# A change to a kernel

A Trainium2 kernel in Tile for eight cores. Each change is traced through the code before it is run; then its result is given, and at the end why.

## The inputs

From the reference program:

~~~python
D_MODEL = 2048
BATCH = 1
SEQ = 256
DEPTH = 1
D_SSM = 1024
SSM_GROUP = 16
N_SSM_GROUPS = D_SSM // SSM_GROUP
SSM_STATE = 64
DT_MIN = 1e-3
DT_MAX = 1e-1
N_HEADS = 8
HEAD_DIM = 128
D_ATT = N_HEADS * HEAD_DIM
Q_BLOCK = 128
N_BRANCHES = 2
D_IN_PROJ = D_SSM + 3 * D_ATT + N_BRANCHES * D_MODEL
N_EXPERT_GROUPS = 4
EXPERTS_PER_GROUP = 8
N_EXPERTS = N_EXPERT_GROUPS * EXPERTS_PER_GROUP
TOP_K_IN_GROUP = 2
D_FF_EXPERT = 512
EPS = 1e-6
kernel_name = "hybrid_s5_stickbreaking_hmoe_block"
~~~

## The kernel

This version passes the check below. Lines that stand in the diff are not repeated here, as marked.

~~~python
from concourse import mybir
import concourse.bass as bass
from concourse.kernels.custom_comms.mesh import tile_mesh_allgather_device, tile_mesh_alltoall_device
ACT = mybir.ActivationFunctionType
ALU = mybir.AluOpType
AX = mybir.AxisListType
f32, bf, f16 = mybir.dt.float32, mybir.dt.bfloat16, mybir.dt.float16
u32 = mybir.dt.uint32
G8 = [list(range(8))]
C8 = ("core_a", "core_b", "hbm")
EPS = 1e-6
MAGIC = 12582912.0
TWO_PI = 6.283185
CAP = 64
DEPTH = 4
def input_shard_spec():
    return {
        "lambda_re": (None, C8, None), "lambda_im": (None, C8, None), "log_dt": (None, C8),
        "ssm_b_re": (None, C8, None, None), "ssm_b_im": (None, C8, None, None),
        "ssm_c_re": (None, C8, None, None), "ssm_c_im": (None, C8, None, None),
        "ssm_d": (None, C8), "w_glu": (None, None, C8),
        "w_branch_ssm": (None, None, C8), "w_branch_att": (None, None, C8), "w_out": (None, None, C8),
        "router_group_w": (None, C8, None), "router_expert_w": (None, C8, None),
        "expert_w_gate": (None, C8, None, None), "expert_w_up": (None, C8, None, None),
        "expert_w_down": (None, C8, None, None),
    }
def kernel(tc, ins, outs):
    with tc.manual_schedule():
        body(tc, ins, outs)
def body(tc, ins, outs):
# ... lines 31 to 46 stand in the diff
    def tt(o, a, b, op, eng=None):
# ... lines 48 to 60 stand in the diff
        if len(flight) >= DEPTH:
            tc.add_manual_dep(i.ins, flight[-DEPTH].ins.name, SYNC, reason="depth")
        flight.append(i)
        return i
    def small(name, shape, src, eng=P):
# ... lines 66 to 87 stand in the diff
        tl = tile(name, [128, 16, w], bf, tag)
        for h in range(2):
            src = w_in[1024 * h:1024 * h + 1024, bass.ds(pid * w + base, w)]
            big(out=tl[:, 8 * h:8 * h + 8, :], in_=src.rearrange("(j p) c -> p j c", p=128))
        return tl
    wu = load_win("wu", 0, 128)
    wq = load_win("wq", 1024, 128)
    wk = load_win("wk", 2048, 128)
    wv = load_win("wv", 3072, 128)
    def rowload(name, src, kt, w, step, tag=None):
        tl = tile(name, [128, kt, w], bf, tag)
        s_ = src.rearrange("(j p) c -> p j c", p=128)
# ... lines 100 to 107 stand in the diff
    wo = rowload("wo", ins["w_out"][0], 16, 256, 4)
    GU = ("expert_w_gate", "expert_w_up")
    def load_gu(e, tags):
        per = 32 // len(tags)
        got = []
        for n, tg_ in enumerate(tags):
            c, k0 = divmod(n * per, 16)
            tl = tile(f"gu{e}_{n}", [128, per, 512], bf, tg_)
            src = ins[GU[c]][0, e].rearrange("(j p) c -> p j c", p=128)
            for h in range(0, per, 2):
                big(out=tl[:, h:h + 2, :], in_=src[:, k0 + h:k0 + h + 2, :])
# ... lines 119 to 139 stand in the diff
    onesf = tile("onesf", [128, 128])
    P.memset(onesf[:], 1.0)
    def t4(name):
        return tile(name, [128, 4])
    lr, li, dt, a0, mag, fr, frt = (t4(n) for n in ("lr", "li", "dt", "a0", "mag", "fr", "frt"))
    V.tensor_copy(out=lr[:], in_=lrb[:])
    V.tensor_copy(out=li[:], in_=lib[:])
    S.activation(out=dt[:], in_=ldt_b[:], func=ACT.Exp)
    tt(a0[:], lr[:], dt[:], ALU.mult)
    S.activation(out=mag[:], in_=a0[:], func=ACT.Exp)
    V.scalar_tensor_tensor(out=fr[:], in0=li[:], scalar=1.0 / 6.283185307179586, in1=dt[:], op0=ALU.mult, op1=ALU.mult)
    def wrap(dst, src, tmp):
        V.tensor_scalar(out=tmp, in0=src, scalar1=MAGIC, scalar2=None, op0=ALU.add)
        V.tensor_scalar(out=tmp, in0=tmp, scalar1=MAGIC, scalar2=None, op0=ALU.subtract)
        V.tensor_tensor(out=dst, in0=src, in1=tmp, op=ALU.subtract)
    wrap(fr[:], fr[:], frt[:])
    sc1 = tile("sc1", [128, 2, 4])
    den, t1, t2, cr, ci, ar, ai = (t4(n) for n in ("den", "t1", "t2", "cr", "ci", "ar", "ai"))
    fa = t4("fa")
    S.activation(out=fa[:], in_=fr[:], func=ACT.Abs)
    S.activation(out=sc1[:, 0, :], in_=fr[:], func=ACT.Sin, scale=TWO_PI)
    S.activation(out=sc1[:, 1, :], in_=fa[:], func=ACT.Sin, scale=-TWO_PI, bias=hpi[:])
    tt(t1[:], lr[:], lr[:], ALU.mult, P)
    tt(t2[:], li[:], li[:], ALU.mult, P)
    tt(den[:], t1[:], t2[:], ALU.add, P)
    V.reciprocal(out=den[:], in_=den[:])
    tt(ar[:], mag[:], sc1[:, 1, :], ALU.mult, P)
    P.tensor_scalar(out=ar[:], in0=ar[:], scalar1=1.0, scalar2=None, op0=ALU.subtract)
    tt(ai[:], mag[:], sc1[:, 0, :], ALU.mult, P)
    tt(t1[:], ar[:], lr[:], ALU.mult, P)
    tt(t2[:], ai[:], li[:], ALU.mult, P)
    tt(cr[:], t1[:], t2[:], ALU.add, P)
    tt(cr[:], cr[:], den[:], ALU.mult, P)
    tt(t1[:], ai[:], lr[:], ALU.mult, P)
    tt(t2[:], ar[:], li[:], ALU.mult, P)
    tt(ci[:], t1[:], t2[:], ALU.subtract, P)
    tt(ci[:], ci[:], den[:], ALU.mult, P)
    ph, pht = tile("ph", [128, 4, 256]), tile("pht", [128, 4, 256])
    SN, CS = tile("SN", [128, 4, 256]), tile("CS", [128, 4, 256])
    def phases():
        for j in range(4):
            V.tensor_scalar(out=ph[:, j, :], in0=io[:], scalar1=fr[:, j:j + 1], scalar2=None, op0=ALU.mult)
        wrap(ph[:], ph[:], pht[:])
    def sincos():
# ... lines 184 to 227 stand in the diff
            V.tensor_scalar(out=hT[:, kt, :], in0=src, scalar1=g1[:, kt:kt + 1], scalar2=None, op0=ALU.mult)
        else:
            S.activation(out=hT[:, kt, :], in_=src, func=ACT.Copy, scale=g1[:, kt:kt + 1])
    def hl(kt, eng=None):
        if eng is P:
            hm = tile(f"hm{kt}", [128, 256], f32, ("tga", "tgs")[kt % 2])
            S.activation(out=hm[:], in_=pxt[kt // 4][:, kt % 4, :], func=ACT.Copy, scale=g1[:, kt:kt + 1])
            tt(hL[:, kt, :], hm[:], hT[:, kt, :], ALU.subtract, P)
            return
        V.scalar_tensor_tensor(out=hL[:, kt, :], in0=pxt[kt // 4][:, kt % 4, :], scalar=g1[:, kt:kt + 1],
                                        in1=hT[:, kt, :], op0=ALU.mult, op1=ALU.subtract)
    ssq, rstd = tile("ssq", [128, 2]), tile("rstd", [128, 2])
    sqj = tile("sqj", [128, 2048], bf, "zGt")
    phases()
    for kt in range(0, 16, 2):
        ht(kt, False)
    sincos()
# ... lines 245 to 251 stand in the diff
    V.scalar_tensor_tensor(out=sqk[:], in0=xt[0][:], scalar=1.0, in1=xt[0][:], op0=ALU.mult, op1=ALU.mult,
                           accum_out=ssq[:, 0:1])
    def inv_rms(dst, src, n):
        V.tensor_scalar(out=dst, in0=src, scalar1=1.0 / n, scalar2=EPS, op0=ALU.mult, op1=ALU.add)
        S.activation(out=dst, in_=dst, func=ACT.Ln)
# ... lines 257 to 284 stand in the diff
        csb = CS[:, j:j + 1, :].to_broadcast([128, 2, 256])
        snb = SN[:, j:j + 1, :].to_broadcast([128, 2, 256])
        pbu = pbus[j]
        tt(m1[:], pbu[:], csb, ALU.mult)
        tt(m2[:], pbu[:], snb, ALU.mult)
        tt(m1[:, 0, :], m1[:, 0, :], m2[:, 1, :], ALU.add)
        tt(m1[:, 1, :], m1[:, 1, :], m2[:, 0, :], ALU.subtract)
# ... lines 292 to 349 stand in the diff
        for i in range(2):
            S.activation(out=sc3[:], in_=pqs[t][:, i, :], func=ACT.Square, scale=rstd[:, t:t + 1],
                         accum_out=ssk[:, 2 * t + i:2 * t + i + 1])
        S.activation(out=vt[:, t, 0, :], in_=pqs[t][:, 2, :], func=ACT.Copy, scale=rstd[:, t:t + 1])
    inv_rms(tot[:], ssk[:], 128.0)
# ... lines 355 to 363 stand in the diff
            T.transpose(pt[:, 128 * t:128 * t + 128], qn[:], idf[:])
        hi_ = tile(f"qh{i}", [128, 256], f16)
        lo_ = tile(f"ql{i}", [128, 256], bf)
# ... lines 367 to 380 stand in the diff
    S.activation(out=ab[:], in_=pz[:], func=ACT.Abs)
    S.activation(out=ab[:], in_=ab[:], func=ACT.Exp, scale=-1.0)
    S.activation(out=ln[:], in_=ab[:], func=ACT.Ln, bias=1.0)
    S.activation(out=zf[:], in_=yT[:], func=ACT.Gelu_apprx_tanh)
# ... lines 385 to 397 stand in the diff
    spm = tile("spm", [128, 384], f32, "ab")
    tt(spm[:], sp[:], mask[:], ALU.mult)
    V.tensor_copy(out=sph[:], in_=spm[:])
    tt(spl[:], spm[:], sph[:], ALU.subtract)
    V.scalar_tensor_tensor(out=lw[:], in0=pz[:], scalar=0.0, in1=ln[:], op0=ALU.min, op1=ALU.subtract)
# ... lines 403 to 409 stand in the diff
        T.matmul(ptl[:, 128:256], lhsT=onesb[:], rhs=s_[:, 256:384], start=False, stop=n == 1)
    for n, s_ in enumerate((sph, spl)):
        T.matmul(ptl[:, 256:384], lhsT=lo_tri[:], rhs=s_[:, 256:384], start=n == 0, stop=n == 1)
    tt(lw[:], lw[:], ptl[:], ALU.subtract)
    we = tile("we", [128, 384], f32, "ln")
# ... lines 415 to 429 stand in the diff
    th = tile("th", [128, 256], f32, "uT")
    S.activation(out=th[:], in_=pgl[:], func=ACT.Tanh, scale=0.5)
    ysh = tile("ysh", [128, 256], f16)
    V.scalar_tensor_tensor(out=ysh[:], in0=th[:], scalar=1.0, in1=zf[:], op0=ALU.add, op1=ALU.mult)
    ysG = tile("ysG", [128, 8, 256], f16, "xa1")
    allgather(ysG[:], ysh[:], "R p f -> S p R f", "ys")
    allgather(yaG[:], yah[:], "R p f -> S p R f", "ya")
    tg = {}
    for nm in "as":
        t_ = tile(f"tg{nm}", [128, 2, 256])
# ... lines 440 to 455 stand in the diff
    P.tensor_scalar(out=rio[:], in0=io[:, 0:4], scalar1=-1.0, scalar2=8.0, op0=ALU.mult, op1=ALU.add)
    P.tensor_copy(out=ow[:], in_=io[:, bass.ds(pvp * 4, 4)])
    rbf = f4("rbf", rbb)
    g2o = f4("g2o", g2o_b)
# ... lines 460 to 470 stand in the diff
    xoT = tile("xoT", [128, 2, 256], f32, "p2", 2)
# ... lines 472 to 478 stand in the diff
    ma, ms = tile("ma", [128, 2, 256], f32, "m1", 2), tile("ms", [128, 2, 256], f32, "m2", 2)
# ... lines 480 to 497 stand in the diff
    for t in range(2):
        for i in range(2):
            T.matmul(pl[:, t, 0:36], lhsT=x1T[:, i, 128 * t:128 * t + 128], rhs=rwg[:, i, :], start=i == 0, stop=i == 1)
    for t in range(2):
        for i in range(2):
            T.matmul(pl[:, t, 36:37], lhsT=x1s[:, i, 128 * t:128 * t + 128], rhs=onesf[:, 0:1], start=i == 0, stop=i == 1)
    lg = tile("lg", [128, 2, 37])
    lgc = V.tensor_copy(out=lg[:], in_=pl[:, :, 0:37])
    lgG = tile("lgG", [128, 8, 74], f32, "tgs")
    allgather(lgG[:], lg[:].rearrange("p t c -> p (t c)"), "R p f -> S p R f", "lg")
# ... lines 508 to 519 stand in the diff
    V.tensor_reduce(out=ls[:].rearrange("p t c -> p (t c)"), in_=lgG[:].rearrange("p r f -> p f r"), axis=AX.X, op=ALU.add)
    r2 = rt("r2", [128, 2])
# ... lines 522 to 528 stand in the diff
    gd = rt("gd", [128, 2, 4])
    tt(gd[:], gl, gmx[:].unsqueeze(2).to_broadcast([128, 2, 4]), ALU.subtract)
    gn = rt("gn", [128, 2, 4])
    S.activation(out=gn[:], in_=gd[:], func=ACT.Exp)
    pri = rt("pri", [128, 2, 4])
    V.scalar_tensor_tensor(out=pri[:], in0=gd[:], scalar=0.0, in1=rio[:].unsqueeze(1).to_broadcast([128, 2, 4]),
                           op0=ALU.is_ge, op1=ALU.mult)
    pmx = rt("pmx", [128, 2])
    V.tensor_reduce(out=pmx[:], in_=pri[:], axis=AX.X, op=ALU.max)
    tt(pri[:], pri[:], pmx[:].unsqueeze(2).to_broadcast([128, 2, 4]), ALU.subtract)
    EL = rt("EL", [128, 2, 4, 8])
    V.scalar_tensor_tensor(out=EL[:], in0=pri[:].unsqueeze(3).to_broadcast([128, 2, 4, 8]), scalar=1e30,
                           in1=L[:, :, 4:36].rearrange("p t (g e) -> p t g e", g=4), op0=ALU.mult, op1=ALU.add)
    mx = rt("mx", [128, 2, 8])
    mi = rt("mi", [128, 2, 8], u32)
    mif = rt("mif", [128, 2, 2])
    for t in range(2):
        V.max(out=mx[:, t, :], in_=EL[:, t].rearrange("p g e -> p (g e)"))
# ... lines 547 to 553 stand in the diff
    tt(o1[:], owb, mif[:, :, 0:1].to_broadcast([128, 2, 4]), ALU.is_equal)
# ... lines 555 to 566 stand in the diff
    for t in range(2):
        v4 = lambda a: a[:, t, :].rearrange("p (e c) -> p e c", e=4)
# ... lines 569 to 578 stand in the diff
                         start=t == 0, stop=t == 1)
            kt = 2 * kp + i
            if i == 0:
                S.activation(out=XT(kt), in_=pg[:, i, :], func=ACT.Copy, scale=g2[:, kt:kt + 1])
            else:
                V.tensor_scalar(out=XT(kt), in0=pg[:, i, :], scalar1=g2[:, kt:kt + 1], scalar2=None, op0=ALU.mult)
    md = rt("md", [128, 2])
    gtop = rt("gtop", [128, 2])
    V.tensor_reduce(out=gtop[:], in_=gn[:], axis=AX.X, op=ALU.add)
    tt(md[:], mx[:, :, 1], mx[:, :, 0], ALU.subtract)
    e1 = rt("e1", [128, 2])
    e2 = rt("e2", [128, 2])
    S.activation(out=e2[:], in_=md[:], func=ACT.Exp)
    V.scalar_tensor_tensor(out=e1[:], in0=e2[:], scalar=1.0, in1=gtop[:], op0=ALU.add, op1=ALU.mult)
    V.reciprocal(out=e1[:], in_=e1[:])
    tt(e2[:], e2[:], e1[:], ALU.mult)
    cw = rt("cw", [128, 2, 4])
    for t in range(2):
        v4 = lambda a: a[:, t, :].rearrange("p (e c) -> p e c", e=4)
        V.tensor_scalar(out=cw[:, t, :], in0=o1[:, t, :], scalar1=e1[:, t:t + 1], scalar2=None, op0=ALU.mult)
# ... lines 599 to 612 stand in the diff
                    T.matmul(ph_[:, ft, c, :], lhsT=gu[e](c, kt)[:, 128 * ft:128 * ft + 128], rhs=XT(kt)[:, 64 * e:64 * e + 64],
                             start=kt == 0, stop=kt == 15)
        sg = cst.tile([128, 4, 64], f32, name="sg", tag="mask")
        S.activation(out=sg[:], in_=ph_[:, :, 0, :], func=ACT.Silu)
# ... lines 617 to 646 stand in the diff
                    T.matmul(pd[64 * ee:64 * ee + 64, :], lhsT=hid[e][:, ft, :], rhs=wdc[dc][e][:, ft, :],
                             start=ft == 0, stop=ft == 3)
            if pr == 0:
                S.copy(out=oc[:, pr, :], in_=pd[:])
            else:
# ... lines 652 to 658 stand in the diff
            i_ = psc[:].rearrange("p (s f) -> p s f", s=8)
            if t == 0:
                S.copy(out=o_, in_=i_)
            else:
                V.tensor_copy(out=o_, in_=i_)
        rv = tB[:, 0:1024].rearrange("p (a b) -> p a b", a=8)
        tile_mesh_alltoall_device(tc, rv, part, replica_groups=G8, stream=f"a2a{dc}")
        sm = cst.tile([128, 2, 64], f32, name="sm")
        V.tensor_reduce(out=sm[:].rearrange("p t f -> p (t f)"), in_=rv.rearrange("p r f -> p f r"), axis=AX.X, op=ALU.add)
        yo = cst.tile([128, 2, 64], bf, name="yo", bufs=2)
        xf = X1[:].rearrange("p r f -> p (r f)")
        for t in range(2):
            off = (pv // 4) * 512 + (pv % 4) * 64 + (1024 * dc + 256 * t)
            tt(yo[:, t, :], sm[:, t, :], xf[:, bass.ds(off, 64)], ALU.add)
        fin = tB[:, 1024:2048].rearrange("p (t r f) -> p t r f", t=2, r=8)
# ... lines 674 to 679 stand in the diff
~~~

## The check

Each version is built for the chip and then run in the instruction-level simulator with its race detector on. The run must end, and the outputs must be finite and agree with the reference within bounds. A version can fail by a data race, a semaphore race, a deadlock, NaN or inf, wrong values, a read of memory that it has not written, or a refusal by the build. The simulator fills memory that was never written with NaN and refuses most reads of bytes that still belong to an earlier tile. Tile gives a tile its slot at its first write; tiles of one tag take their slots in the order in which the code first writes them, while other ready work may be reordered; a deadlock over slots is found when the kernel is built. The race detector takes semaphore waits and drains, with what follows from them, as order. Queue order serves between TensorE's matmuls and transposes, except in the row-tile case below; on another engine it does not order a compute instruction's write after an earlier compute instruction's read, whatever the distance. It also counts as data races, when nothing orders them, two engines on one PSUM bank and 32-partition quadrant, reads included; two matmuls from different row tiles of one tiling mode into one bank and quadrant; and two Pool instructions in which different Q7 cores both read or both write the same 16 partitions, the cores being counted from each operand's start partition. A wait on an engine's compute instruction covers its earlier compute instructions. Most reads of SBUF or PSUM bytes last written under another tensor's name are refused, padding included.

## Change 1, to the kernel above

~~~diff
--- before.py
+++ after.py
@@ -31,16 +31,14 @@
     nc = tc.nc
     V, S, T, P, Q = nc.vector, nc.scalar, nc.tensor, nc.gpsimd, nc.sync
     out = outs[0]
+    ROW = COL = lambda j: {}
     SYNC = mybir.DependencyInfo(mybir.DependencyClass.Sync, mybir.DependencyReason.DATA)
     def allgather(dst, src, pat, stream):
         tile_mesh_allgather_device(tc, dst, src, pat, replica_groups=G8, stream=stream)
     cst = tc.alloc_tile_pool(name="cst", bufs=1)
-    psum = tc.alloc_tile_pool(name="ps", bufs=6, space=bass.MemoryType.PSUM)
-    pst = tc.alloc_tile_pool(name="pst", bufs=2, space=bass.MemoryType.PSUM)
-    def mm(name, shape=(128, 512), dt=f32):
-        return psum.tile(list(shape), dt, name=name, tag="mm")
-    def tr(name, shape=(128, 512), dt=f32):
-        return pst.tile(list(shape), dt, name=name, tag="tr")
+    psum = tc.alloc_tile_pool(name="ps", bufs=1, space=bass.MemoryType.PSUM)
+    def bank(k, name, shape=(128, 512), dt=f32):
+        return psum.tile(list(shape), dt, name=name, tag=f"b{k}")
     def tile(name, shape, dt_=f32, tag=None, bufs=None):
         kw = {} if bufs is None else {"bufs": bufs}
         return cst.tile(list(shape), dt_, name=name, tag=tag or name, **kw)
@@ -48,13 +46,13 @@
         (eng or V).tensor_tensor(out=o, in0=a, in1=b, op=op)
     dmy = tile("dmy", [128, 512], bf)
     V.memset(dmy[:], 0.0)
-    def warm(n, after=None, name="w"):
-        pw = tr(f"warm{name}")
+    def warm(n, bk, after=None, name="w"):
+        pw = bank(bk, f"warm{name}")
         for _ in range(n):
             i = T.matmul(pw[:], lhsT=dmy[:, 0:128], rhs=dmy[:], start=True, stop=True)
             if after is not None:
                 tc.add_manual_dep(i.ins, after.ins.name, SYNC, reason="warm")
-    warm(7, name="0")
+    warm(9, 6, name="0")
     flight = []
     def big(**kw):
         i = Q.dma_start(**kw)
@@ -66,22 +64,26 @@
         b = tile(name + "_b", shape, bf)
         eng.dma_start(out=b[:], in_=src)
         return b
+    S.preload_act_table_set("natural_log_exp_and_others")
+    io = tile("io", [128, 256])
+    P.iota(io[:], pattern=[[1, 256]], base=0, channel_multiplier=0, allow_small_or_imprecise_dtypes=True)
+    ip = tile("ip", [128, 1])
+    P.iota(ip[:], pattern=[[0, 1]], base=0, channel_multiplier=1, allow_small_or_imprecise_dtypes=True)
     lrb = small("lr", [128, 4], ins["lambda_re"][0].rearrange("(j g) p -> (g p) j", g=2), eng=S)
     lib = small("li", [128, 4], ins["lambda_im"][0].rearrange("(j g) p -> (g p) j", g=2), eng=S)
     ldt_b = tile("ldt_b", [128, 4], bf)
     for g in range(2):
-        S.dma_start(out=ldt_b[64 * g:64 * g + 64, :],
+        P.dma_start(out=ldt_b[64 * g:64 * g + 64, :],
                     in_=ins["log_dt"][0].rearrange("(j g) -> g j", g=2)[g].partition_broadcast(64))
     xt = [tile(f"x{t}", [128, 2048], bf, f"xa{t}") for t in range(2)]
     for h in range(2):
         for t in range(2):
             Q.dma_start(out=xt[t][:, 1024 * h:1024 * h + 1024], in_=ins["x"][0, 128 * t:128 * t + 128, 1024 * h:1024 * h + 1024])
     g1b = small("g1", [16, 128], ins["attn_norm_g"][0].rearrange("(j p) -> j p", p=128), eng=S)
-    bre = small("bre", [128, 4, 16], ins["ssm_b_re"][0].rearrange("(j g) p h -> (g p) j h", g=2), eng=S)
-    bim = small("bim", [128, 4, 16], ins["ssm_b_im"][0].rearrange("(j g) p h -> (g p) j h", g=2), eng=S)
-    cre = small("cre", [128, 64], ins["ssm_c_re"][0].rearrange("g h p -> (g h) p"), eng=S)
-    cim = small("cim", [128, 64], ins["ssm_c_im"][0].rearrange("g h p -> (g h) p"), eng=S)
-    S.preload_act_table_set("natural_log_exp_and_others")
+    cre = small("cre", [128, 64], ins["ssm_c_re"][0].rearrange("g h p -> (g h) p"))
+    cim = small("cim", [128, 64], ins["ssm_c_im"][0].rearrange("g h p -> (g h) p"))
+    bre = small("bre", [128, 4, 16], ins["ssm_b_re"][0].rearrange("(j g) p h -> (g p) j h", g=2))
+    bim = small("bim", [128, 4, 16], ins["ssm_b_im"][0].rearrange("(j g) p h -> (g p) j h", g=2))
     pid = nc.sync.partition_id()
     w_in = ins["w_in"][0]
     def load_win(name, base, w, tag=None):
@@ -100,8 +102,20 @@
         for h in range(0, kt, step):
             big(out=tl[:, h:h + step, :], in_=s_[:, h:h + step, :])
         return tl
+    gqb = small("gq", [128, 1], ins["q_norm_g"][0].unsqueeze(1), eng=Q)
+    gkb = small("gk", [128, 1], ins["k_norm_g"][0].unsqueeze(1), eng=Q)
+    dskb = small("dsk", [128, 1], ins["ssm_d"][0].unsqueeze(1), eng=Q)
+    wga = load_win("wga", 6144, 256)
     wgs = load_win("wgs", 4096, 256)
-    wga = load_win("wga", 6144, 256)
+    rwb, rbb = tile("rwb", [128, 2, 36], bf), tile("rbb", [128, 36], bf)
+    xo = tile("xo", [128, 2, 256], bf)
+    Q.dma_start(out=xo[:], in_=ins["x"][0][:, bass.ds(pid * 256, 256)].rearrange("(t p) c -> p t c", p=128))
+    g2b = small("g2", [16, 128], ins["ffn_norm_g"][0].rearrange("(j p) -> j p", p=128), eng=Q)
+    g2o_b = small("g2o", [128, 2], ins["ffn_norm_g"][0, bass.ds(pid * 256, 256)].rearrange("(j p) -> p j", p=128), eng=Q)
+    Q.dma_start(out=rwb[:, :, 0:4], in_=ins["router_group_w"][0].rearrange("(j p) c -> p j c", p=128))
+    Q.dma_start(out=rwb[:, :, 4:36], in_=ins["router_expert_w"][0].rearrange("(j p) c -> p j c", p=128))
+    Q.dma_start(out=rbb[:, 0:4], in_=ins["router_group_b"][0].partition_broadcast(128))
+    Q.dma_start(out=rbb[:, 4:36], in_=ins["router_expert_b"][0].partition_broadcast(128))
     wglu = rowload("wglu", ins["w_glu"][0], 8, 128, 8)
     wba = rowload("wba", ins["w_branch_att"][0], 8, 256, 4)
     wbs = rowload("wbs", ins["w_branch_ssm"][0], 8, 256, 4)
@@ -119,21 +133,21 @@
             got.append(tl)
         return lambda c, kt: got[(c * 16 + kt) // per][:, (c * 16 + kt) % per, :]
     gu = [load_gu(0, [f"E0{n}" for n in range(8)])]
-    io = tile("io", [128, 256])
-    P.iota(io[:], pattern=[[1, 256]], base=0, channel_multiplier=0, allow_small_or_imprecise_dtypes=True)
-    ip = tile("ip", [128, 1])
-    P.iota(ip[:], pattern=[[0, 1]], base=0, channel_multiplier=1, allow_small_or_imprecise_dtypes=True)
     idf = tile("idf", [128, 128])
     V.tensor_scalar(out=idf[:], in0=io[:, 0:128], scalar1=ip[:], scalar2=None, op0=ALU.is_equal)
     idb = tile("idb", [128, 128], bf)
     V.tensor_copy(out=idb[:], in_=idf[:])
     hpi = tile("hpi", [128, 1])
     V.memset(hpi[:], 1.5707963)
-    gm, gm2 = tile("gm", [128, 8]), tile("gm2", [128, 8])
-    P.tensor_scalar(out=gm2[:], in0=io[:, 0:8], scalar1=16.0, scalar2=ip[:], op0=ALU.mult, op1=ALU.subtract)
-    P.tensor_scalar(out=gm[:], in0=gm2[:], scalar1=0.0, scalar2=None, op0=ALU.is_le)
-    P.tensor_scalar(out=gm2[:], in0=gm2[:], scalar1=-16.0, scalar2=None, op0=ALU.is_gt)
-    tt(gm[:], gm[:], gm2[:], ALU.mult, P)
+    pm2, gi = tile("pm2", [128, 2]), tile("gi", [128, 8])
+    P.tensor_scalar(out=gi[:], in0=io[:, 0:8], scalar1=16.0, scalar2=ip[:], op0=ALU.mult, op1=ALU.subtract)
+    P.tensor_scalar(out=gi[:], in0=gi[:], scalar1=0.0, scalar2=None, op0=ALU.is_le)
+    alt = tile("alt", [128, 4, 2])
+    P.memset(alt[:, :, 0:1], 1.0)
+    P.memset(alt[:, :, 1:2], -1.0)
+    tt(gi[:], gi[:], alt[:].rearrange("p a b -> p (a b)"), ALU.mult, P)
+    V.tensor_reduce(out=pm2[:, 0:1], in_=gi[:], axis=AX.X, op=ALU.add)
+    P.tensor_scalar(out=pm2[:, 1:2], in0=pm2[:, 0:1], scalar1=-1.0, scalar2=1.0, op0=ALU.mult, op1=ALU.add)
     sm2 = tile("sm2", [128, 2])
     P.tensor_scalar(out=sm2[:, 1:2], in0=ip[:], scalar1=64.0, scalar2=None, op0=ALU.is_ge)
     P.tensor_scalar(out=sm2[:, 0:1], in0=ip[:], scalar1=64.0, scalar2=None, op0=ALU.is_lt)
@@ -184,44 +198,46 @@
         S.activation(out=SN[:], in_=ph[:], func=ACT.Sin, scale=TWO_PI)
         S.activation(out=pht[:], in_=ph[:], func=ACT.Abs)
         S.activation(out=CS[:], in_=pht[:], func=ACT.Sin, scale=-TWO_PI, bias=hpi[:])
-    BC = tile("BC", [128, 5, 4, 128], f32, "bc")
+    BT, CT = tile("BT", [128, 2, 128]), tile("CT", [128, 3, 128], bf)
     bb1, bb2 = tile("bb1", [128, 4, 16]), tile("bb2", [128, 4, 16])
-    blks = []
-    for nm, c_ in (("r", cre), ("i", cim)):
-        blk = tile(f"cblk{nm}", [128, 8, 64], f32, "m2", 2)
-        tt(blk[:], c_[:].unsqueeze(1).to_broadcast([128, 8, 64]), gm[:].unsqueeze(2).to_broadcast([128, 8, 64]), ALU.mult, P)
-        blks.append(blk[:].rearrange("p (j g) c -> p j (g c)", g=2))
-    for nm, (x1, y1, x2, y2, op) in {"r": (bre, cr, bim, ci, ALU.subtract), "i": (bim, cr, bre, ci, ALU.add)}.items():
-        blk = tile(f"blk{nm}", [128, 640], f32, "m1", 2)
-        P.memset(blk[:], 0.0)
+    cblk = tile("cblk", [128, 2, 2, 64], bf)
+    for n, c_ in enumerate((cre, cim)):
+        for g in range(2):
+            P.tensor_scalar(out=cblk[:, n, g, :], in0=c_[:], scalar1=pm2[:, g:g + 1], scalar2=None, op0=ALU.mult)
+    bblk = tile("bblk", [128, 2, 4, 2, 16])
+    for n, (x1, y1, x2, y2, op) in enumerate(((bre, cr, bim, ci, ALU.subtract), (bim, cr, bre, ci, ALU.add))):
         tt(bb1[:], x1[:], y1[:].unsqueeze(2).to_broadcast([128, 4, 16]), ALU.mult, P)
         tt(bb2[:], x2[:], y2[:].unsqueeze(2).to_broadcast([128, 4, 16]), ALU.mult, P)
         tt(bb1[:], bb1[:], bb2[:], op, P)
-        diagv = blk[:].rearrange("p (j c) -> p j c", c=160)[:, :, 0:32].rearrange("p j (g h) -> p j g h", g=2)
         for g in range(2):
-            P.tensor_scalar(out=diagv[:, :, g, :], in0=bb1[:], scalar1=sm2[:, g:g + 1], scalar2=None, op0=ALU.mult)
-        blks.append(blk[:, 0:512].rearrange("p (j c) -> p j c", c=128))
-    def flip(n, outs_):
-        pt = tr(f"flip{n}", (128, 4, 128))
-        for j in range(4):
-            T.transpose(pt[:, j, :], blks[n][:, j, :], idf[:])
-        for slot, sgn in outs_:
-            S.mul(out=BC[:, slot], in_=pt[:], mul=sgn)
-    CrP, CrM, CiM, BTr, BTi = (BC[:, i] for i in range(5))
+            P.tensor_scalar(out=bblk[:, n, :, g, :], in0=bb1[:], scalar1=sm2[:, g:g + 1], scalar2=None, op0=ALU.mult)
+    def flip_b():
+        pt = bank(7, "flipb", (128, 2, 128))
+        for n in range(2):
+            T.transpose(pt[:, n, :], bblk[:, n].rearrange("p j g h -> p (j g h)"), idf[:])
+        S.copy(out=BT[:], in_=pt[:])
+    def flip_c():
+        pt = bank(6, "flipc", (128, 2, 128), bf)
+        for n in range(2):
+            T.transpose(pt[:, n, :], cblk[:, n].rearrange("p g c -> p (g c)"), idb[:])
+        S.copy(out=CT[:, 0, :], in_=pt[:, 0, :])
+        S.mul(out=CT[:, 1:3, :], in_=pt[:], mul=-1.0)
+    CrP, CrM, CiM = (CT[:, i, :] for i in range(3))
     g1 = tile("g1", [128, 16])
-    pg1 = tr("pg1", (128, 16), bf)
-    T.transpose(pg1[:], g1b[:], idb[0:16, 0:16])
-    V.tensor_copy(out=g1[:], in_=pg1[:])
+    pg1 = bank(7, "pg1", (128, 16), bf)
     hT = tile("hT", [128, 16, 256], f16, "hx0")
     hL = tile("hL", [128, 16, 256], bf, "hx1")
     pxt = []
     for b in range(4):
-        pt = mm(f"xtr{b}", (128, 4, 256), bf)
+        pt = bank(b, f"xtr{b}", (128, 4, 256), bf)
         pxt.append(pt)
         for k in range(4):
             kt = 4 * b + k
             for t in range(2):
                 T.transpose(pt[:, k, 128 * t:128 * t + 128], xt[t][:, 128 * kt:128 * kt + 128], idb[:])
+        if b == 0:
+            T.transpose(pg1[:], g1b[:], idb[0:16, 0:16])
+            V.tensor_copy(out=g1[:], in_=pg1[:])
     def ht(kt, on_v):
         src = pxt[kt // 4][:, kt % 4, :]
         if on_v:
@@ -245,7 +261,7 @@
     S.activation(out=sqj[:], in_=xt[1][:], func=ACT.Square, accum_out=ssq[:, 1:2])
     for kt in range(1, 16, 2):
         ht(kt, True)
-    pu = mm("pu", (128, 256))
+    pu = bank(4, "pu", (128, 256))
     for kt in range(16):
         T.matmul(pu[:], lhsT=wu[:, kt, :], rhs=hT[:, kt, :], start=kt == 0, stop=kt == 15)
     sqk = tile("sqk", [128, 2048], bf, "E17")
@@ -257,28 +273,39 @@
         S.activation(out=dst, in_=dst, func=ACT.Exp, scale=-0.5)
     S.preload_act_table_set("natural_log_exp_and_others")
     inv_rms(rstd[:], ssq[:], 2048.0)
-    hl(0), hl(1), hl(2), hl(3)
+    for kt in range(9):
+        hl(kt)
     diag = tile("diag", [128, 2, 128], f32, "yT")
     for t in range(2):
         V.tensor_scalar(out=diag[:, t, :], in0=idf[:], scalar1=rstd[:, t:t + 1], scalar2=None, op0=ALU.mult)
-    for n, o_ in ((2, ((3, 1.0),)), (3, ((4, 1.0),))):
-        flip(n, o_)
-    pb = tr("rbp", (128, 256))
+    flip_c()
+    flip_b()
+    pb = bank(5, "rbp", (128, 256))
     T.matmul(pb[:], lhsT=onesf[:], rhs=diag[:].rearrange("p t c -> p (t c)"), start=True, stop=True)
     RB = tile("RB", [128, 256])
     S.copy(out=RB[:], in_=pb[:])
     uT = tile("uT", [128, 256])
     tt(uT[:], pu[:], RB[:], ALU.mult)
-    for n, o_ in ((0, ((0, 1.0), (1, -1.0))), (1, ((2, -1.0),))):
-        flip(n, o_)
-    for kt in range(4, 7):
+    def later_consts():
+        lo_tri = tile("lo_tri", [128, 128], bf)
+        P.tensor_scalar(out=lo_tri[:], in0=io[:, 0:128], scalar1=ip[:], scalar2=None, op0=ALU.is_lt)
+        onesb = tile("onesb", [128, 128], bf)
+        P.memset(onesb[:], 1.0)
+        mask = tile("mask", [128, 384])
+        P.memset(mask[:, 128:256], 1.0)
+        for c0 in (0, 256):
+            P.tensor_scalar(out=mask[:, c0:c0 + 128], in0=io[:, 0:128], scalar1=ip[:], scalar2=None, op0=ALU.is_gt)
+        return lo_tri, onesb, mask
+    lo_tri, onesb, mask = later_consts()
+    for kt in range(9, 12):
         hl(kt, P)
-    py = mm("py", (128, 256))
+    py = bank(5, "py", (128, 256))
     pbus, sw = {}, {}
     def ssm_bu(j):
-        pbus[j] = mm(f"pbu{j}", (128, 2, 256))
-        for c, B in enumerate((BTr, BTi)):
-            T.matmul(pbus[j][:, c, :], lhsT=B[:, j, :], rhs=uT[:], start=True, stop=True)
+        pbus[j] = bank((6, 7, 0, 1)[j], f"pbu{j}", (128, 2, 256))
+        r = slice(32 * j, 32 * j + 32)
+        for c in range(2):
+            T.matmul(pbus[j][:, c, :], lhsT=BT[r, c, :], rhs=uT[r, :], start=True, stop=True, **ROW(j))
     def ssm_scan(j):
         m1 = tile(f"m1_{j}", [128, 2, 256], f32, "m1", 2)
         m2 = tile(f"m2_{j}", [128, 2, 256], f32, "m2", 2)
@@ -292,58 +319,57 @@
         for c in range(2):
             V.tensor_tensor_scan(out=m2[:, c, :], data0=mag[:, j:j + 1].to_broadcast([128, 256]), data1=m1[:, c, :],
                                  initial=0.0, op0=ALU.mult, op1=ALU.add)
-        p2 = tile(f"p2_{j}", [128, 2, 256], f32, "p2", 2)
-        e1 = V if j == 3 else P
-        tt(m1[:], m2[:], csb, ALU.mult, P)
-        tt(p2[:], m2[:], snb, ALU.mult, e1)
-        sw[j] = (m1, p2)
+        p1 = tile(f"p1_{j}", [128, 2, 256], f16, "p1", 2)
+        p2 = tile(f"p2_{j}", [128, 2, 256], f16, "p2", 2)
+        tt(p1[:], m2[:], csb, ALU.mult, P)
+        tt(p2[:], m2[:], snb, ALU.mult, V if j == 3 else P)
+        sw[j] = (p1, p2)
     def ssm_out(j):
         p1, p2 = sw[j]
         for n, (l, r) in enumerate(((CrP, p1[:, 0, :]), (CiM, p1[:, 1, :]), (CrM, p2[:, 1, :]), (CiM, p2[:, 0, :]))):
-            T.matmul(py[:], lhsT=l[:, j, :], rhs=r, start=(j == 0 and n == 0), stop=(j == 3 and n == 3))
+            T.matmul(py[32 * j:32 * j + 32, :], lhsT=l[:, 32 * j:32 * j + 32], rhs=r, start=n == 0, stop=n == 3, **COL(j))
     tot, ssk = tile("tot", [128, 4]), tile("ssk", [128, 4])
     pqs = [None, None]
-    def proj(t, i):
+    def proj(t, i, lo):
+        if i == 0 and not lo:
+            pqs[t] = bank((4, 2)[t], f"pq{t}", (128, 3, 128))
+        w, h = (wq, wk, wv)[i], (hT, hL)[lo]
+        for kt in range(16):
+            T.matmul(pqs[t][:, i, :], lhsT=h[:, kt, 128 * t:128 * t + 128], rhs=w[:, kt, :],
+                     start=(kt == 0 and not lo), stop=(kt == 15 and lo == 1))
+    pgs = {}
+    def gate(nm, w, bk, i):
         if i == 0:
-            pqs[t] = mm(f"pq{t}", (128, 3, 128))
-        w = (wq, wk, wv)[i]
-        for hi, h in enumerate((hT, hL)):
-            for kt in range(16):
-                T.matmul(pqs[t][:, i, :], lhsT=h[:, kt, 128 * t:128 * t + 128], rhs=w[:, kt, :],
-                         start=(kt == 0 and hi == 0), stop=(kt == 15 and hi == 1))
-    ssm_bu(0)
+            pgs[nm] = bank(bk, f"pg{nm}", (128, 2, 256))
+        for kt in range(16):
+            T.matmul(pgs[nm][:, i, :], lhsT=w[:, kt, 128 * i:128 * i + 128], rhs=hT[:, kt, :], start=kt == 0, stop=kt == 15)
+    for j in range(4):
+        ssm_bu(j)
+    gu.append(load_gu(1, ("pht", "wu") + tuple(f"E1{n}" for n in range(2, 8))))
     ssm_scan(0)
-    for kt in range(7, 16):
+    for i in range(3):
+        proj(0, i, 0)
+    ssm_scan(1)
+    for kt in range(12, 16):
         hl(kt)
-    ssm_bu(1)
-    gu.append(load_gu(1, ("pht", "wu") + tuple(f"E1{n}" for n in range(2, 8))))
-    ssm_scan(1)
+    ssm_out(0)
     for i in range(3):
-        proj(0, i)
-    ssm_bu(2)
-    ssm_out(0)
+        proj(0, i, 1)
     ssm_scan(2)
     for i in range(3):
-        proj(1, i)
-    ssm_bu(3)
+        proj(1, i, 0)
+        proj(1, i, 1)
     ssm_out(1)
-    lo_tri = tile("lo_tri", [128, 128], bf)
-    P.tensor_scalar(out=lo_tri[:], in0=io[:, 0:128], scalar1=ip[:], scalar2=None, op0=ALU.is_lt)
-    onesb = tile("onesb", [128, 128], bf)
-    P.memset(onesb[:], 1.0)
-    mask = tile("mask", [128, 384])
-    P.memset(mask[:, 128:256], 1.0)
-    for c0 in (0, 256):
-        P.tensor_scalar(out=mask[:, c0:c0 + 128], in0=io[:, 0:128], scalar1=ip[:], scalar2=None, op0=ALU.is_gt)
     def f4(name, src, eng=P):
         t_ = tile(name, src.shape)
         eng.tensor_copy(out=t_[:], in_=src[:])
         return t_
-    dsk = f4("dsk", small("dsk", [128, 1], ins["ssm_d"][0].unsqueeze(1)))
-    gq = f4("gq", small("gq", [128, 1], ins["q_norm_g"][0].unsqueeze(1)))
-    gk = f4("gk", small("gk", [128, 1], ins["k_norm_g"][0].unsqueeze(1)))
+    dsk, gq, gk = f4("dsk", dskb), f4("gq", gqb), f4("gk", gkb)
     P.tensor_scalar(out=gq[:], in0=gq[:], scalar1=128.0 ** -0.5, scalar2=None, op0=ALU.mult)
     ssm_scan(3)
+    gate("a", wga, 3, 0)
+    ssm_out(2)
+    gate("a", wga, 3, 1)
     vt = tile("vt", [128, 2, 2, 128], f16)
     sc3 = tile("sc3", [128, 128], f32, "sc3")
     for t in range(2):
@@ -355,9 +381,10 @@
     for t in range(2):
         V.tensor_scalar(out=tot[:, 2 * t:2 * t + 2], in0=tot[:, 2 * t:2 * t + 2], scalar1=rstd[:, t:t + 1],
                         scalar2=None, op0=ALU.mult)
+    ssm_out(3)
     qkT = []
     for i, g in ((0, gq), (1, gk)):
-        pt = tr(f"qkt{i}", (128, 256))
+        pt = bank((6, 7)[i], f"qkt{i}", (128, 256))
         for t in range(2):
             qn = tile(f"qn{i}{t}", [128, 128], f32, "qn", 2)
             S.activation(out=qn[:], in_=pqs[t][:, i, :], func=ACT.Copy, scale=tot[:, 2 * t + i:2 * t + i + 1])
@@ -367,14 +394,12 @@
         S.activation(out=hi_[:], in_=pt[:], func=ACT.Copy, scale=g[:])
         V.scalar_tensor_tensor(out=lo_[:], in0=pt[:], scalar=g[:], in1=hi_[:], op0=ALU.mult, op1=ALU.subtract)
         qkT.append((hi_, lo_))
-    ssm_out(2)
     (qh, ql), (kh, kl) = qkT
-    pz = mm("pz", (128, 384))
+    pz = bank(0, "pz", (128, 384))
     for kb, (c0, q0) in enumerate(((0, 0), (256, 128))):
         nq = 256 - q0
         for n, (l, r) in enumerate(((kh, qh), (kh, ql), (kl, qh))):
             T.matmul(pz[:, c0:c0 + nq], lhsT=l[:, 128 * kb:128 * kb + 128], rhs=r[:, q0:256], start=n == 0, stop=n == 2)
-    ssm_out(3)
     yT, zf, zh = tile("yT", [128, 256], f32, "yT"), tile("zf", [128, 256]), tile("zh", [128, 256], f16)
     V.scalar_tensor_tensor(out=yT[:], in0=uT[:], scalar=dsk[:], in1=py[:], op0=ALU.mult, op1=ALU.add)
     ab, ln = tile("ab", [128, 384]), tile("ln", [128, 384])
@@ -385,13 +410,6 @@
     V.tensor_copy(out=zh[:], in_=zf[:])
     zG = tile("zG", [128, 8, 256], f16, "zGt")
     allgather(zG[:], zh[:], "R p f -> S p R f", "z")
-    pgs = {}
-    def gate(nm, w):
-        pgs[nm] = mm(f"pg{nm}", (128, 2, 256))
-        for i in range(2):
-            for kt in range(16):
-                T.matmul(pgs[nm][:, i, :], lhsT=w[:, kt, 128 * i:128 * i + 128], rhs=hT[:, kt, :], start=kt == 0, stop=kt == 15)
-    gate("a", wga)
     sp, lw = tile("sp", [128, 384]), tile("lw", [128, 384])
     V.scalar_tensor_tensor(out=sp[:], in0=pz[:], scalar=0.0, in1=ln[:], op0=ALU.max, op1=ALU.add)
     sph, spl = tile("sph", [128, 384], bf), tile("spl", [128, 384], bf)
@@ -403,7 +421,8 @@
     for t in range(2):
         V.scalar_tensor_tensor(out=vt[:, t, 1, :], in0=pqs[t][:, 2, :], scalar=rstd[:, t:t + 1], in1=vt[:, t, 0, :],
                                op0=ALU.mult, op1=ALU.subtract)
-    ptl = mm("ptl", (128, 384))
+    gate("s", wgs, 1, 0)
+    ptl = bank(6, "ptl", (128, 384))
     for n, s_ in enumerate((sph, spl)):
         T.matmul(ptl[:, 0:256], lhsT=lo_tri[:], rhs=s_[:, 0:256], start=n == 0, stop=False)
     for n, s_ in enumerate((sph, spl)):
@@ -415,15 +434,15 @@
     S.activation(out=we[:], in_=lw[:], func=ACT.Exp)
     wT = tile("wT", [128, 384], f16)
     tt(wT[:], we[:], mask[:], ALU.mult)
-    gate("s", wgs)
-    pa = mm("pa", (128, 256))
+    pgl = bank(5, "pgl", (128, 256))
+    for kt in range(8):
+        T.matmul(pgl[:], lhsT=wglu[:, kt, :], rhs=zG[:, kt, :], start=kt == 0, stop=kt == 7)
+    pa = bank(7, "pa", (128, 256))
     for n in range(2):
         T.matmul(pa[:], lhsT=vt[:, 0, n, :], rhs=wT[:, 0:256], start=n == 0, stop=False)
     for n in range(2):
         T.matmul(pa[:, 128:256], lhsT=vt[:, 1, n, :], rhs=wT[:, 256:384], start=False, stop=n == 1)
-    pgl = mm("pgl", (128, 256))
-    for kt in range(8):
-        T.matmul(pgl[:], lhsT=wglu[:, kt, :], rhs=zG[:, kt, :], start=kt == 0, stop=kt == 7)
+    gate("s", wgs, 1, 1)
     yah = tile("yah", [128, 256], f16)
     V.tensor_copy(out=yah[:], in_=pa[:])
     yaG = tile("yaG", [128, 8, 256], f16, "ph")
@@ -440,16 +459,7 @@
         tt(t_[:], pgs[nm][:], RB[:].unsqueeze(1).to_broadcast([128, 2, 256]), ALU.mult)
         S.activation(out=t_[:], in_=t_[:], func=ACT.Tanh, scale=0.5)
         tg[nm] = t_
-    rwb, rbb = tile("rwb", [128, 2, 36], bf), tile("rbb", [128, 36], bf)
-    xo = tile("xo", [128, 2, 256], bf, "spl")
     pvp = nc.gpsimd.partition_id()
-    P.dma_start(out=xo[:], in_=ins["x"][0][:, bass.ds(pvp * 256, 256)].rearrange("(t p) c -> p t c", p=128))
-    g2b = small("g2", [16, 128], ins["ffn_norm_g"][0].rearrange("(j p) -> j p", p=128))
-    g2o_b = small("g2o", [128, 2], ins["ffn_norm_g"][0, bass.ds(pvp * 256, 256)].rearrange("(j p) -> p j", p=128))
-    P.dma_start(out=rwb[:, :, 0:4], in_=ins["router_group_w"][0].rearrange("(j p) c -> p j c", p=128))
-    P.dma_start(out=rwb[:, :, 4:36], in_=ins["router_expert_w"][0].rearrange("(j p) c -> p j c", p=128))
-    P.dma_start(out=rbb[:, 0:4], in_=ins["router_group_b"][0].partition_broadcast(128))
-    P.dma_start(out=rbb[:, 4:36], in_=ins["router_expert_b"][0].partition_broadcast(128))
     up_tri = tile("up_tri", [128, 128], bf)
     P.tensor_scalar(out=up_tri[:], in0=io[:, 0:128], scalar1=ip[:], scalar2=None, op0=ALU.is_gt)
     rio, ow = tile("rio", [128, 4]), tile("ow", [128, 4])
@@ -460,11 +470,11 @@
     rwg = tile("rwg", [128, 2, 36])
     for i in range(2):
         P.tensor_scalar(out=rwg[:, i, :], in0=rwb[:, i, :], scalar1=g2o[:, i:i + 1], scalar2=None, op0=ALU.mult)
-    pxo = tr("pxo", (128, 2, 256), bf)
+    pxo = bank(6, "pxo", (128, 2, 256), bf)
     for i in range(2):
         for t in range(2):
             T.transpose(pxo[:, i, 128 * t:128 * t + 128], xo[:, t, 128 * i:128 * i + 128], idb[:])
-    pg2 = tr("pg2", (128, 16), bf)
+    pg2 = bank(5, "pg2", (128, 16), bf)
     T.transpose(pg2[:], g2b[:], idb[0:16, 0:16])
     g2 = tile("g2", [128, 16])
     V.tensor_copy(out=g2[:], in_=pg2[:])
@@ -472,7 +482,7 @@
     S.copy(out=xoT[:], in_=pxo[:])
     pbr = {}
     for nm, w, gG in (("s", wbs, ysG), ("a", wba, yaG)):
-        pbr[nm] = mm(f"pbr{nm}", (128, 2, 256))
+        pbr[nm] = bank({"s": 0, "a": 4}[nm], f"pbr{nm}", (128, 2, 256))
         for i in range(2):
             for kt in range(8):
                 T.matmul(pbr[nm][:, i, :], lhsT=w[:, kt, 128 * i:128 * i + 128], rhs=gG[:, kt, :], start=kt == 0, stop=kt == 7)
@@ -480,18 +490,19 @@
     V.scalar_tensor_tensor(out=ms[:], in0=tg["s"][:], scalar=1.0, in1=pbr["s"][:], op0=ALU.add, op1=ALU.mult)
     V.scalar_tensor_tensor(out=ma[:], in0=tg["a"][:], scalar=1.0, in1=pbr["a"][:], op0=ALU.add, op1=ALU.mult)
     mh = tile("mh", [128, 2, 256], f16, "yT")
-    V.scalar_tensor_tensor(out=mh[:], in0=ms[:], scalar=0.5, in1=ma[:], op0=ALU.mult, op1=ALU.add)
+    mhc = V.scalar_tensor_tensor(out=mh[:], in0=ms[:], scalar=0.5, in1=ma[:], op0=ALU.mult, op1=ALU.add)
+    warm(14, 5, after=mhc, name="m")
     mG = tile("mG", [128, 8, 512], f16, "hx0")
     allgather(mG[:], mh[:].rearrange("p i t -> p (i t)"), "R p f -> S p R f", "m")
-    po = mm("po", (128, 2, 256))
+    po = bank(2, "po", (128, 2, 256))
     for i in range(2):
         for kt in range(16):
             T.matmul(po[:, i, :], lhsT=wo[:, kt, 128 * i:128 * i + 128],
                      rhs=mG[:, kt // 2, 256 * (kt % 2):256 * (kt % 2) + 256], start=kt == 0, stop=kt == 15)
     x1T = tile("x1T", [128, 2, 256], f32, "m2", 2)
     x1s = tile("x1s", [128, 2, 256], f32, "m1", 2)
-    pl = tr("pl", (128, 2, 64))
-    px1 = tr("px1", (128, 2, 256))
+    pl = bank(6, "pl", (128, 2, 64))
+    px1 = bank(7, "px1", (128, 2, 256))
     for i in range(2):
         V.scalar_tensor_tensor(out=x1T[:, i, :], in0=po[:, i, :], scalar=0.5, in1=xoT[:, i, :], op0=ALU.mult, op1=ALU.add)
         S.activation(out=x1s[:, i, :], in_=x1T[:, i, :], func=ACT.Square)
@@ -508,12 +519,12 @@
     for t in range(2):
         for i in range(2):
             T.transpose(px1[:, t, 128 * i:128 * i + 128], x1T[:, i, 128 * t:128 * t + 128], idf[:])
-    warm(10, after=lgc, name="1")
+    warm(10, 5, after=lgc, name="1")
     x1h = tile("x1h", [128, 2, 256], f16, "RB")
     S.copy(out=x1h[:], in_=px1[:])
-    X1 = tile("X1", [128, 8, 512], f16, "bc")
+    X1 = tile("X1", [128, 8, 512], f16, "wo")
     allgather(X1[:], x1h[:].rearrange("p t c -> p (t c)"), "R p f -> S p R f", "x1")
-    gu.append(load_gu(2, ("zGt", "xa1", "xa0", "SN", "CS", "wq", "wk", "wv")))
+    gu.append(load_gu(2, ("xa0", "wq", "wk", "wv", "SN", "CS", "zGt", "xa1")))
     gu.append(load_gu(3, ("hx1", "wgs", "wga", "hx0")))
     rt = tile
     ls = rt("ls", [128, 2, 37])
@@ -522,7 +533,8 @@
     inv_rms(r2[:], ls[:, :, 36], 2048.0)
     L = rt("L", [128, 2, 36])
     for t in range(2):
-        V.scalar_tensor_tensor(out=L[:, t, :], in0=ls[:, t, 0:36], scalar=r2[:, t:t + 1], in1=rbf[:], op0=ALU.mult, op1=ALU.add)
+        Lc = V.scalar_tensor_tensor(out=L[:, t, :], in0=ls[:, t, 0:36], scalar=r2[:, t:t + 1], in1=rbf[:], op0=ALU.mult, op1=ALU.add)
+    warm(6, 5, after=Lc, name="3")
     gl = L[:, :, 0:4]
     gmx = rt("gmx", [128, 2])
     V.tensor_reduce(out=gmx[:], in_=gl, axis=AX.X, op=ALU.max)
@@ -547,7 +559,7 @@
     for t in range(2):
         V.max_index(out=mi[:, t, :], in_max=mx[:, t, :], in_values=EL[:, t].rearrange("p g e -> p (g e)"))
     elc = V.tensor_copy(out=mif[:], in_=mi[:, :, 0:2])
-    warm(6, after=elc, name="2")
+    warm(3, 5, after=elc, name="2")
     o1 = rt("o1", [128, 2, 4])
     o2 = rt("o2", [128, 2, 4])
     owb = ow[:].unsqueeze(1).to_broadcast([128, 2, 4])
@@ -555,12 +567,13 @@
     tt(o2[:], owb, mif[:, :, 1:2].to_broadcast([128, 2, 4]), ALU.is_equal)
     selb = rt("selb", [128, 2, 4], bf)
     tt(selb[:], o1[:], o2[:], ALU.add)
-    pp = tr("pp", (128, 2, 4))
+    pp = bank(6, "pp", (128, 2, 4))
     T.matmul(pp[:, 0, :], lhsT=up_tri[:], rhs=selb[:, 0, :], start=True, stop=True)
     T.matmul(pp[:, 1, :], lhsT=onesb[:], rhs=selb[:, 0, :], start=True, stop=False)
     T.matmul(pp[:, 1, :], lhsT=up_tri[:], rhs=selb[:, 1, :], start=False, stop=True)
     pm = rt("pm", [128, 2, 4])
-    V.scalar_tensor_tensor(out=pm[:], in0=pp[:], scalar=1.0, in1=selb[:], op0=ALU.add, op1=ALU.mult)
+    pmc = V.scalar_tensor_tensor(out=pm[:], in0=pp[:], scalar=1.0, in1=selb[:], op0=ALU.add, op1=ALU.mult)
+    warm(3, 5, after=pmc, name="4")
     Sg = rt("Sg", [128, 2, 256], f16, "ab")
     Sc = rt("Sc", [128, 2, 256], bf, "ln")
     So = rt("So", [128, 2, 256], bf, "sp")
@@ -569,10 +582,10 @@
         tt(v4(So), io[:, 1:65].unsqueeze(1).to_broadcast([128, 4, 64]), pm[:, t, :].unsqueeze(2).to_broadcast([128, 4, 64]), ALU.is_equal)
         V.tensor_scalar(out=Sg[:, t, :], in0=So[:, t, :], scalar1=r2[:, t:t + 1], scalar2=None, op0=ALU.mult)
     XTs = [cst.tile([128, 4, 256], bf, name=f"XT{n}", tag=tg_, bufs=b_)
-           for n, (tg_, b_) in enumerate((("p2", 2), ("p2", 2), ("tga", 1), ("m2", 2)))]
+           for n, (tg_, b_) in enumerate((("m1", 2), ("m2", 2), ("tga", 1), ("SN", 1)))]
     XT = lambda kt: XTs[kt // 4][:, kt % 4, :]
     for kp in range(8):
-        pg = mm(f"pga{kp}", (128, 2, 256))
+        pg = bank((0, 1, 2, 3, 4, 7)[kp % 6], f"pga{kp}", (128, 2, 256))
         for i in range(2):
             for t in range(2):
                 T.matmul(pg[:, i, :], lhsT=X1[:, kp, 256 * t + 128 * i:256 * t + 128 * i + 128], rhs=Sg[:, t, :],
@@ -599,14 +612,14 @@
         V.scalar_tensor_tensor(out=cw[:, t, :], in0=o2[:, t, :], scalar=e2[:, t:t + 1], in1=cw[:, t, :], op0=ALU.mult, op1=ALU.add)
         tt(v4(Sc), v4(So), cw[:, t, :].unsqueeze(2).to_broadcast([128, 4, 64]), ALU.mult)
     PT = cst.tile([128, 2, 256], bf, name="PT", tag="lw")
-    ppt = tr("ppt", (128, 2, 256), bf)
+    ppt = bank(6, "ppt", (128, 2, 256), bf)
     for pr in range(2):
         for t in range(2):
             T.transpose(ppt[:, pr, 128 * t:128 * t + 128], Sc[:, t, 128 * pr:128 * pr + 128], idb[:])
     V.tensor_copy(out=PT[:], in_=ppt[:])
     hid = []
     for e in range(4):
-        ph_ = mm(f"ph{e}", (128, 4, 2, 64))
+        ph_ = bank(e, f"ph{e}", (128, 4, 2, 64))
         for ft in range(4):
             for c in range(2):
                 for kt in range(16):
@@ -617,30 +630,25 @@
         hd = cst.tile([128, 4, 64], bf, name=f"hid{e}", tag=("qh0", "ql0", "qh1", "ql1")[e])
         tt(hd[:], sg[:], ph_[:, :, 1, :], ALU.mult)
         hid.append(hd)
-    DT = (("wo", "wo", "wba", "wbs"), ("E00", "E01", "E02", "E03"), ("E04", "E05", "E06", "E07"), ("pht", "wu", "E12", "E13"))
+    DT = (("E00", "E01", "wba", "wbs"), ("E02", "E03", "E04", "E05"), ("E06", "E07", "pht", "wu"), ("E12", "E13", "E14", "E15"))
     wdc = []
     for dc in range(4):
         got = []
         for e in range(4):
-            if DT[dc][e] == "wo":
-                if e == 0:
-                    both = cst.tile([128, 2, 4, 512], bf, name="wdw", tag="wo")
-                tl = both[:, e]
-            else:
-                tl = cst.tile([128, 4, 512], bf, name=f"wd{dc}{e}", tag=DT[dc][e])[:]
+            tl = cst.tile([128, 4, 512], bf, name=f"wd{dc}{e}", tag=DT[dc][e])[:]
             src = ins["expert_w_down"][0, e].rearrange("(j p) c -> p j c", p=128)[:, :, 512 * dc:512 * dc + 512]
             for h in range(0, 4, 2):
                 big(out=tl[:, h:h + 2, :], in_=src[:, h:h + 2, :])
             got.append(tl)
         wdc.append(got)
     pv = nc.vector.partition_id()
-    TA, TB = ("E14", "E15", "E16", "E17"), ("xa0", "xa1", "zGt", "SN")
+    TA, TB = ("E16", "E17", "xa0", "xa1"), ("zGt", "wq", "wk", "wv")
     for dc in range(4):
         tA = cst.tile([128, 2048], bf, name=f"tA{dc}", tag=TA[dc])
         tB = cst.tile([128, 2048], bf, name=f"tB{dc}", tag=TB[dc])
         oc = tA[:, 0:1024].rearrange("p (a b) -> p a b", a=2)
         for pr in range(2):
-            pd = mm(f"pd{dc}{pr}")
+            pd = bank(4 + pr, f"pd{dc}{pr}")
             for ee in range(2):
                 e = 2 * pr + ee
                 for ft in range(4):
@@ -652,7 +660,7 @@
                 V.tensor_copy(out=oc[:, pr, :], in_=pd[:])
         part = tA[:, 1024:2048].rearrange("p (a b) -> p a b", a=8)
         for t in range(2):
-            psc = mm(f"psc{dc}{t}")
+            psc = bank(6 + t, f"psc{dc}{t}")
             for pr in range(2):
                 T.matmul(psc[:], lhsT=PT[:, pr, 128 * t:128 * t + 128], rhs=oc[:, pr, :], start=pr == 0, stop=pr == 1)
             o_ = part[:, :, 64 * t:64 * t + 64]
@@ -674,6 +682,5 @@
         allgather(fin, yo[:], "R p t f -> S p t R f", f"fin{dc}")
         Q.dma_start(out=out[0][:, 512 * dc:512 * dc + 512].rearrange("(t p) c -> p t c", p=128),
                     in_=fin.rearrange("p t r f -> p t (r f)"))
-    pst.release()
     psum.release()
     cst.release()
~~~

### Trace

1. The diff by hunk.
- Setup: two PSUM pools (6+2 banks) become one pool with tags b0..b7, bufs=1. `ROW = COL = lambda j: {}`. `warm` takes a bank.
- Loads: the table preload, `io` and `ip` move up; small loads change queue. `gqb`, `gkb`, `dskb`, `xo`, `rwb`, `rbb`, `g2b`, `g2o_b` move to the sync queue.
- Constants: `gm` becomes `pm2`/`gi`/`alt`; `BC` becomes `BT`, `CT`; `blk` becomes `cblk`, `bblk`.
- Transposes: `flip_b` in b7, `flip_c` in b6, `pg1` in b7, `xtr0..3` in b0..b3.
- SSM: `pbu` in b6,b7,b0,b1 with K=32 slices; `p1`,`p2` are f16 under tags p1,p2; `py` is written in four 32-partition strips.
- `proj` is split into hi and lo calls; `gate` into two halves.
- Attention, gates, branches, router: every PSUM tile is given a bank; warm calls are added.
- Late SBUF tags: `X1` to "wo"; `load_gu(2)` reordered; `XTs` to m1, m2, tga, SN; `DT`, `TA`, `TB` reassigned.

2. Bank tags: can any bank's sequence close on itself? b0: xtr0, pbu2, pz, pbrs, pga0, pga6, ph0. xtr0 is last read by hl(0..3), inside `for kt in range(9)`, before the pbu matmuls. b1: xtr1, pbu3, pgs, pga1, pga7, ph1; hl(4..7) also lie in that loop. b2: xtr2, pq1, po, pga2, ph2; hl(8..11) come before `proj(1, 0, 0)`. b3: xtr3, pga, pga3, ph3; hl(12..15) precede `gate("a", wga, 3, 0)`. b4: pu, pq0, pbra, pga4, pd; `uT` reads pu before pq0. b5: rbp, py, pgl, pg2, the warms, pd. b6: warm0, flipc, pbu0, qkt0, ptl, pxo, pl, pp, ppt, psc. b7: pg1, flipb, pbu1, qkt1, pa, px1, pga5, psc. In each, the earlier tile's last reader stands before the next tile's first write.

3. Row tiles: do matmuls of different row tiles meet in one bank? `bank((6, 7, 0, 1)[j], ...)` gives j=0..3 four different banks, and both c values in one bank share row tile j. Later full-array tiles wait for VectorE's reads of pbu. For j=3 the operands start at partition 96 and py's strip at partition 96; the Trainium skill's TensorE page allows start partitions 0/32/64/96. With `{}` nothing explicit is passed, and whether the builder infers 96 is not printed.

4. py strips: each j starts its own group with `start=n == 0` on rows 32j..32j+31. The PSUM page of the Trainium skill says that a first matmul clears the bank in the quadrants it writes only, so the four groups do not disturb each other.

5. `BT` layout: bblk is [128, 4, 2, 16], flattened to 128 columns j·32+g·16+h, so after the transpose rows 32j..32j+31 hold block j, matching uT's rows. CT columns 32j..32j+31 are groups 2j and 2j+1 of c, and pm2 separates odd from even groups by the alternating sum: group index G gives G+1 terms of +1,-1, so 1 for even G and 0 for odd. Column 1 is 1 minus that. Shapes and meaning agree.

6. proj: does splitting hi and lo keep the sums? The flag is `start=(kt == 0 and not lo)`. For t=0 the order is (0,0,0), (0,1,0), (0,2,0), then `ssm_out(0)`, then (0,0,1), (0,1,1), (0,2,1). All three i share one bank (b4, 128 columns each). The start of (0,1,0) clears the written bits of the whole bank on all quadrants, columns 0..127 included; that of (0,2,0) clears those of columns 128..255. (0,0,1) then begins with start=False on clear bits, so its first matmul overwrites the hi sum of q, and (0,1,1) does the same to k. Only v keeps its hi sum. For t=1 each hi call is followed directly by its lo call, which is sound. q and k of tokens 0..127 are thus lo residues only: certain wrong values on a chip.

7. Gates: (a,0) has finished all 16 matmuls before (a,1) starts, so clearing bits there loses nothing. The same holds for "s" in b1.

8. Late SBUF tags, tag by tag. `load_gu(2, ("xa0", "wq", "wk", "wv", "SN", "CS", "zGt", "xa1"))` has 8 tags, so per=4 and tile n holds c, k0 = divmod(4n, 16). Tile n=4, `gu2_4`, has tag "SN", c=1, kt 0..3, 4096 bytes a partition. It is first written by `big(...)` in that call, just after the X1 allgather, once the scans release the SN table.

9. Next user of "SN": `XTs` has `("SN", 1)` as its fourth pair, so `XT3` is a tile of the same pool cst, tag "SN", one slot. Its first write is `S.activation(out=XT(kt), ...)` at kp=6, i=0, kt=12. Can it have the slot then? It needs gu2_4 released, after gu2_4's last reader. That reader is `lhsT=gu[e](c, kt)` with e=2, c=1, kt=0..3, in the `ph_` loop after the gather.

10. Do those matmuls depend on XT3? ph2 is in program order after ph0, and ph0 reads `rhs=XT(kt)` for kt 0..15, so kt=12 reads XT3. Even within e=2, ft=0, c=0 runs through kt=15 before c=1 on the in-order TensorE queue, and the last gu2_4 reads at ft=3 follow many XT3 reads. Hence XT3's write waits for gu2_4's release, that release waits for matmuls behind reads of XT3, and those wait for XT3's write. Could the order of the tag swap, XT3 taking the slot first? Tiles of one tag are first written in code order, and load_gu(2) stands earlier. Does "SN" have a second slot? `tile("SN", ...)` takes the pool's bufs=1 and XTs says 1. The cycle stands.

11. The other XT tags: m1 and m2 have two slots, and their last earlier users x1s, x1T, ma, ms are read before the gather. tga is read by `ma`. None is among gu[1..3]'s tags. X1 on "wo" follows po's matmuls, and x1h waits on px1, so that closes.

12. DT and TB: "E00".."E07", pht, wu, E12..E17 belong to gu[0] and gu[1], released by ph0 and ph1; xa0, xa1, zGt, wq, wk, wv belong to gu[2], read by ph2 before the tA/tB writes. No cycle.

13. Weighing. Two faults follow from printed lines: lost hi sums in pq0 (wrong values on a chip), and the slot cycle on "SN" between gu2_4 and XT3. The slot cycle holds on every schedule and is found when the kernel is built, so it comes first. The inference of tile position 96 remains a smaller risk of refusal. The forecast is a deadlock over the SN slot.

Verdict before the run: it deadlocks (chance of passing: 2 in 100).

### Result

The version deadlocked.

~~~text
concourse.bass_interp.DeadlockException: Deadlock detected!
Tile wd00_1842 (needed by I-1843, InstDMACopy from kernel.py::58) is waiting for a slot of tag 'E00' of pool 'cst' (bufs=1); all of that tag's slots are held by gu0_0_193.
Tile tB0_1893 (needed by I-1924, InstRemoteDMABroadcastHostgenTriggerAnt from custom_comms/mesh.py::135) is waiting for a slot of tag 'zGt' of pool 'cst' (bufs=1); all of that tag's slots are held by gu2_6_1136.
Tile XT3_1229 (needed by I-1275, InstActivation from kernel.py::595) is waiting for a slot of tag 'SN' of pool 'cst' (bufs=1); all of that tag's slots are held by gu2_4_1130.
If the tiles on a line above must be live at the same time, raise bufs= for their tag or give some of them another tag.
Core 0, ins I-1276, InstMatmult from kernel.py::591 deadlocked waiting for instruction I-1275, InstActivation from kernel.py::595 to complete in instruction I-1276
Core 0, ins I-1277, InstMatmult from kernel.py::591 deadlocked waiting for instruction I-1275, InstActivation from kernel.py::595 to complete in instruction I-1277
Core 0, ins I-1277, InstMatmult from kernel.py::591 deadlocked waiting for instruction I-1276, InstMatmult from kernel.py::591 to start in instruction I-1277
Core 0, ins I-1278, InstTensorScalarPtr from kernel.py::597 deadlocked waiting for instruction I-1275, InstActivation from kernel.py::595 to complete in instruction I-1278
Core 0, ins I-1278, InstTensorScalarPtr from kernel.py::597 deadlocked waiting for instruction I-1277, InstMatmult from kernel.py::591 to complete in instruction I-1278
Core 0, ins I-1280, InstMatmult from kernel.py::591 deadlocked waiting for instruction I-1277, InstMatmult from kernel.py::591 to start in instruction I-1280
Core 0, ins I-1282, InstActivation from kernel.py::595 deadlocked waiting for instruction I-1281, InstMatmult from kernel.py::591 to complete in instruction I-1282
[cut]
~~~

## Why change 1 failed

Another version passed the same check. Against the failing version:

~~~diff
--- before.py
+++ after.py
@@ -336,7 +336,7 @@
         w, h = (wq, wk, wv)[i], (hT, hL)[lo]
         for kt in range(16):
             T.matmul(pqs[t][:, i, :], lhsT=h[:, kt, 128 * t:128 * t + 128], rhs=w[:, kt, :],
-                     start=(kt == 0 and not lo), stop=(kt == 15 and lo == 1))
+                     start=(i == 0 and kt == 0 and not lo), stop=(i == 2 and kt == 15 and lo == 1))
     pgs = {}
     def gate(nm, w, bk, i):
         if i == 0:
@@ -582,7 +582,7 @@
         tt(v4(So), io[:, 1:65].unsqueeze(1).to_broadcast([128, 4, 64]), pm[:, t, :].unsqueeze(2).to_broadcast([128, 4, 64]), ALU.is_equal)
         V.tensor_scalar(out=Sg[:, t, :], in0=So[:, t, :], scalar1=r2[:, t:t + 1], scalar2=None, op0=ALU.mult)
     XTs = [cst.tile([128, 4, 256], bf, name=f"XT{n}", tag=tg_, bufs=b_)
-           for n, (tg_, b_) in enumerate((("m1", 2), ("m2", 2), ("tga", 1), ("SN", 1)))]
+           for n, (tg_, b_) in enumerate((("m1", 2), ("m2", 2), ("tga", 1), ("ph", 1)))]
     XT = lambda kt: XTs[kt // 4][:, kt % 4, :]
     for kp in range(8):
         pg = bank((0, 1, 2, 3, 4, 7)[kp % 6], f"pga{kp}", (128, 2, 256))
~~~

The rule comes from the message and the pool code: a tag with `bufs=1` has one slot, handed over only when the earlier tile's last use, read or write, is done.

`load_gu(2, ("xa0", "wq", "wk", "wv", "SN", "CS", "zGt", "xa1"))` gives tile 4 the tag "SN". With `per` = 4, `divmod(16, 16)` is (1, 0), so `gu2_4` holds the up weights for kt 0 to 3 of expert 2. The changed `XTs` puts XT3 on `("SN", 1)` as well. XT3's first write is the activation at kp = 6, i = 0 (kt = 12), I-1275. It needs `gu2_4` released; the readers of `gu2_4` are the e = 2 matmuls of the `ph_` loop. Those stand on TensorE behind e = 0 matmuls that read `XT(12)`. Each waits for the other.

I-1276, a matmul of the same gather, waits for I-1275, and what follows is stuck too. The lines for `wd00` (held by `gu0_0`) and `tB0` (held by `gu2_6`) are likely consequences: those slots would be freed by `ph_` matmuls that never run.

In the passing kernel "SN" was also in `load_gu(2)`, but XT3 sat on "m2". The repair's `("ph", 1)` cures it: "ph" is in no `load_gu` list, and its last tile, `yaG`, is read by the branch matmuls before the gather.

On a chip. The build stops while the instructions are being ordered, so no program exists and nothing reaches a chip.

The trace in hindsight. The forecast was right, and by the real cause. Steps 8 to 10 decided it: `gu2_4`, the tag "SN" and the first write of XT3 are the names in the message, which shows I-1275 as an activation.

Step 5 gives the shape of `bblk` without its n axis: the tile is [128, 2, 4, 2, 16], and [128, 4, 2, 16] is the slice `bblk[:, n]` that is transposed. Its conclusion stands.

Step 6's second fault was not run. It follows from the flag `start=(kt == 0 and not lo)` and the bank-wide clearing that the PSUM page of the Trainium skill states: q and k of tokens 0 to 127 lose their hi sums. The passing version does not have it: `start=(i == 0 and kt == 0 and not lo)` leaves one clearing matmul per bank.

Step 3's open doubt over strips at partition 96 is settled for the build and simulator: the version that passed keeps those lines.

To carry over. When a change moves a tile to another tag with one slot, list that tag's tiles in code order and check that the earlier tile's last reader does not depend on the later tile's first write, prefetched weights included.
